# A change to a kernel

A Trainium2 kernel in Tile. Each change is traced through the code before it is run; then its result is given, and at the end why.

## The inputs

From the reference program:

~~~python
D_MODEL = 1024
BATCH = 1
SEQ = 1024
DEPTH = 2
N_MIXERS = 2
HG_HEADS = 8
HG_DK = D_MODEL // HG_HEADS
HG_DV = D_MODEL // HG_HEADS
HG_KDIM = HG_HEADS * HG_DK
HG_VDIM = HG_HEADS * HG_DV
HG_CHUNK = 64
N_HGRN = (DEPTH + 1) // 2
LRU_WIDTH = D_MODEL
LRU_BLOCKS = 4
LRU_BW = LRU_WIDTH // LRU_BLOCKS
CONV_WIDTH = 4
LRU_C = 8.0
N_LRU = DEPTH // 2
D_FF = ((8 * D_MODEL // 3 + 255) // 256) * 256
EPS = 1e-6
kernel_name = "hgrn2_rglru_interleaved_trunk"
_drawn_inputs = setup_inputs
def setup_inputs(seed: int = 0) -> dict:
    key = jax.random.key(seed)
    ks = jax.random.split(key, 24)
    f32 = jnp.float32
    D = D_MODEL
    def nrm(k, shape, fan_in):
        return jax.random.normal(k, shape, f32) * (fan_in ** -0.5)
    x = jax.random.normal(ks[0], (BATCH, SEQ, D), f32)
    norm_mix = 1.0 + 0.02 * jax.random.normal(ks[1], (DEPTH, D), f32)
    norm_ffn = 1.0 + 0.02 * jax.random.normal(ks[2], (DEPTH, D), f32)
    norm_final = 1.0 + 0.02 * jax.random.normal(ks[3], (D,), f32)
    hgrn_w_in = nrm(ks[4], (N_HGRN, D, 2 * HG_KDIM + 2 * HG_VDIM), D)
    hgrn_lb = 0.1 * jax.random.normal(ks[5], (N_HGRN + 1, HG_KDIM), f32)
    hgrn_norm = 1.0 + 0.02 * jax.random.normal(ks[6], (N_HGRN, HG_DV), f32)
    hgrn_w_out = nrm(ks[7], (N_HGRN, HG_VDIM, D), HG_VDIM)
    lru_w_in = nrm(ks[8], (N_LRU, D, 2 * LRU_WIDTH), D)
    lru_conv_w = nrm(ks[9], (N_LRU, CONV_WIDTH, LRU_WIDTH), CONV_WIDTH)
    lru_conv_b = 0.01 * jax.random.normal(ks[10], (N_LRU, LRU_WIDTH), f32)
    lru_wa = nrm(ks[11], (N_LRU, LRU_BLOCKS, LRU_BW, LRU_BW), LRU_BW)
    lru_ba = 0.01 * jax.random.normal(ks[12], (N_LRU, LRU_WIDTH), f32)
    lru_wx = nrm(ks[13], (N_LRU, LRU_BLOCKS, LRU_BW, LRU_BW), LRU_BW)
    lru_bx = 0.01 * jax.random.normal(ks[14], (N_LRU, LRU_WIDTH), f32)
    a0 = jax.random.uniform(ks[15], (N_LRU, LRU_WIDTH), f32, 0.9, 0.999)
    s = a0 ** (1.0 / LRU_C)
    lru_lambda = jnp.log(s) - jnp.log1p(-s)
    lru_w_out = nrm(ks[16], (N_LRU, LRU_WIDTH, D), LRU_WIDTH)
    ffn_w_in = nrm(ks[17], (DEPTH, D, 2 * D_FF), D)
    ffn_w_out = nrm(ks[18], (DEPTH, D_FF, D), D_FF)
    return {"x": x, "norm_mix": norm_mix, "norm_ffn": norm_ffn, "norm_final": norm_final,
            "hgrn_w_in": hgrn_w_in, "hgrn_lb": hgrn_lb, "hgrn_norm": hgrn_norm, "hgrn_w_out": hgrn_w_out,
            "lru_w_in": lru_w_in, "lru_conv_w": lru_conv_w, "lru_conv_b": lru_conv_b,
            "lru_wa": lru_wa, "lru_ba": lru_ba, "lru_wx": lru_wx, "lru_bx": lru_bx,
            "lru_lambda": lru_lambda, "lru_w_out": lru_w_out,
            "ffn_w_in": ffn_w_in, "ffn_w_out": ffn_w_out}
def setup_inputs(seed=0):
    import zlib
    import numpy as np
    out = dict(_drawn_inputs(seed))
    spreads = {}
    factors = {'norm_ffn': 2.933,
     'norm_final': 27.164,
     'hgrn_lb': 6.736,
     'hgrn_norm': 4.136,
     'lru_ba': 200.0,
     'lru_bx': 64.0,
     'lru_conv_b': 8.0,
     'lru_wa': 3.044}
    for name, (base, spread) in spreads.items():
        noise = np.random.default_rng([zlib.crc32(name.encode()), seed]).standard_normal(out[name].shape)
        drawn = base * np.exp(spread * noise) if base else spread * noise
        out[name] = __import__('jax').numpy.asarray(drawn.astype(out[name].dtype))
    for name, factor in factors.items():
        out[name] = (out[name] * factor).astype(out[name].dtype)
    return out
~~~

## The kernel

This version passes the check below. Parts that the changes do not touch are left out, as marked.

~~~python
import math
from contextlib import ExitStack
import concourse.bass as bass
import concourse.tile as tile
from concourse import mybir
from concourse.masks import make_identity
from concourse._compat import with_exitstack
F32 = mybir.dt.float32
F32R = mybir.dt.float32r
I32 = mybir.dt.int32
U8 = mybir.dt.uint8
AF = mybir.ActivationFunctionType
ALU = mybir.AluOpType
P = 128
H = 512
EPS = 1e-6
GELU_C = 0.7978845608028654
N_ST, N_OUT = 7000.0, 1500.0
BLO = "010"
DELAY = {
    "n10": (7000.0, 3000.0),
    "n11": (6400.0, 2500.0),
    "n20": (7000.0, 3000.0),
    "n21": (7000.0, 3000.0),
    "n30": (8300.0, 3650.0),
    "n31": (3900.0, 4450.0),
}
TAILS = (1, 3)
GRP = 4
LASTO = ((0, 0), None, (1, 0), None, (0, 1), (1, 1))
G_PL = 5500.0
LATE = 1
LASTC = 2
N_F, N_G = 2000.0, 2000.0
XC = 8, 0
Q1, Q2, Q3, Q4 = 4000.0, 600.0, 9000.0, 4
W_AT = (4, 6)
AHEAD = 3
NBT = 1
BT = ("F", "slab")
WL = "01000"
G_LV, G_PK, G_PU, G_PO, LAG = 1300.0, 1000.0, 1500.0, 5500.0, 1000.0
# ... lines 43 to 66 left out
):
    nc = tc.nc
    _, S, D = x.shape
    KT = D // P
    NHALF = S // H
    CPH = H // P
    DFF = ffn_w_out.shape[1]
    NH = hgrn_w_in.shape[2] // (4 * P)
    NB = lru_wa.shape[1]
    cp = ctx.enter_context(tc.tile_pool(name="const", bufs=1))
    sp = ctx.enter_context(tc.tile_pool(name="work", bufs=2))
    ps = ctx.enter_context(tc.tile_pool(name="psum", bufs=8, space=bass.MemoryType.PSUM))
    dp = ctx.enter_context(tc.tile_pool(name="spill", bufs=1, space=bass.MemoryType.DRAM))
    keep = tc.keep_in_program_order
    fix = [True]
    def ordered(f):
        def g(*args, **kwargs):
            ins = f(*args, **kwargs)
            return keep(ins) if fix[0] else ins
        return g
    tt = ordered(nc.vector.tensor_tensor)
    ts = ordered(nc.vector.tensor_scalar)
    stt = ordered(nc.vector.scalar_tensor_tensor)
# ... lines 90 to 93 left out
    BUFS = {"slab": 57, "x": 16, "raw": 6, "whi": 6, "wlo": 6, "F": 1}
    def t2k(tag, name, dtype=F32):
        return sp.tile([P, H], dtype, tag=tag, name=name, bufs=BUFS.get(tag, 2))
    def slab(name, dtype=F32):
        return t2k("slab", name, dtype)
    def psb(name):
        return ps.tile([P, H], F32, tag="p", name=name, bufs=8)
    def pe(ins):
        return keep(ins)
    ident = cp.tile([P, P], F32, name="ident")
    make_identity(nc, ident[:])
    ones = cp.tile([P, P], F32, name="ones")
    nc.vector.memset(ones[:], 1.0)
    identi = cp.tile([P, P], U8, name="identi")
    nc.vector.tensor_copy(identi[:], ident[:])
    masks = {}
    def make_mask(m):
# ... lines 111 to 125 left out
        mi = cp.tile([P, P], U8, name=f"mask{m}")
# ... lines 127 to 129 left out
    xd = {(d, half): dp.tile([P, H], F32, name=f"xd{d}_{half}") for half in range(NHALF) for d in range(KT)}
    def half_of(d, half):
        if (d, half) not in xT:
            xT[d, half] = t2k("x", f"xT{d}_{half}")
        return xT[d, half][:]
    def put_away(d, half):
        nc.sync.dma_start(xd[d, half][:], half_of(d, half))
        del xT[d, half]
    def bring_back(ds, half):
        for d in ds:
            keep(nc.sync.dma_start(half_of(d, half), xd[d, half][:]))
    xr, sq0 = {}, {}
    def load_x(half, d):
        xr[half, d] = slab(f"xr{half}_{d}")
        dma(
            xr[half, d][:].rearrange("p (c f) -> p c f", f=P),
            x[0, half * H : (half + 1) * H, d * P : (d + 1) * P].rearrange("(c p) f -> p c f", p=P),
        )
    def turn_x(half, d):
        pt = psb(f"ptx{half}_{d}")
        for i in range(CPH):
            pe(nc.tensor.transpose(pt[:, i * P : (i + 1) * P], xr[half, d][:, i * P : (i + 1) * P], ident[:]))
        return pt
    def square_x(half, d):
        sq = t2k("A" if d else "u", f"sqx{half}_{d}")
        act(sq[:], xr[half, d][:], AF.Square)
        if d:
            keep(nc.gpsimd.tensor_tensor(sq0[half][:], sq0[half][:], sq[:], ALU.add))
        else:
            sq0[half] = sq
    def factors_x(half):
        st = sp.tile([P, CPH], F32, tag="st0", name=f"st0_{half}")
        sq = sq0[half][:].rearrange("p (c f) -> p c f", f=P)
        keep(nc.vector.tensor_reduce(st[:], sq, mybir.AxisListType.X, ALU.add))
        rs = cp.tile([P, CPH], F32, name=f"rsx{half}")
        vcopy(rs[:], rsqrt(f"n0{half}", st[:], 1.0 / D, CPH))
        return rs[:]
    def split(name, src, tag="slab", lo_engine=None, kept=False):
        hi = t2k({"slab": "slab", "w": "whi"}[tag], f"hi_{name}", F32R)
        lo = t2k({"slab": "slab", "w": "wlo"}[tag], f"lo_{name}", F32R)
        act(hi[:], src, AF.Copy)
        ins = (lo_engine.tensor_tensor if lo_engine else tt)(lo[:], src, hi[:], ALU.subtract)
        if kept:
            keep(ins)
        return hi, lo
    def halves(name, src, lo_engine=None):
        hi, lo = slab(f"hi_{name}", F32R), slab(f"lo_{name}", F32R)
        act(hi[:], src, AF.Copy)
        sub = (lo_engine or nc.vector).tensor_tensor
        return (hi, lo), lambda: keep(sub(lo[:], src, hi[:], ALU.subtract))
    def load(name, src):
        raw = t2k("raw", f"raw_{name}")
        w = raw[:]
        if len(src.shape) == 3:
            w = w.rearrange("p (k f) -> p k f", k=src.shape[1])
        dma(w, src)
        return raw[:]
    def w_cols(name, w, c0, tag="w", lo_engine=None):
        src = w[:, c0 : c0 + P].rearrange("(k p) f -> p k f", p=P)
        raws = [load(f"{name}_{j}", src[:, 4 * j : 4 * j + 4, :]) for j in range(KT // 4)]
        res = []
        for j, raw in enumerate(raws):
            hi, lo = split(f"{name}_{j}", raw, tag, lo_engine)
            res += [(hi[:, k * P : (k + 1) * P], lo[:, k * P : (k + 1) * P]) for k in range(4)]
        return res
    def w_row(name, w, r, lo_engine=None, tag="w"):
        raws = [load(f"{name}_{j}", w[r : r + P, j * H : (j + 1) * H]) for j in range(D // H)]
        res = []
        for j, raw in enumerate(raws):
            hi, lo = split(f"{name}_{j}", raw, tag, lo_engine)
            res += [(hi[:, k * P : (k + 1) * P], lo[:, k * P : (k + 1) * P]) for k in range(4)]
        return res
    clock = [0.0]
    jobs, cores = [], []
    def step(c):
        try:
            c[1] = clock[0] + next(c[0])
        except StopIteration:
            (cores if c in cores else jobs).remove(c)
    def tick(ns):
        clock[0] += ns
        for c in jobs[:]:
            if c[1] <= clock[0]:
                step(c)
        for c in cores[:2]:
            if c[1] <= clock[0]:
                step(c)
    def start(gen):
        c = [gen, clock[0]]
        jobs.append(c)
        return c
    def finish(c):
        while c in jobs:
            step(c)
    def gemm(pt, ops, first=True, last=True, skip=False, ns=648):
        n = len(ops)
        for i, ((wh, wl), (xh, xl)) in enumerate(ops):
            st = (first and i == 0, last and i == n - 1)
            pe(mm(pt, wh, xh, start=st[0], stop=False, skip_group_check=skip))
            pe(mm(pt, wh, xl, start=False, stop=False, skip_group_check=skip))
            pe(mm(pt, wl, xh, start=False, stop=st[1], skip_group_check=skip))
            tick(ns)
    def rsqrt(name, src, scale, n):
        m = sp.tile([P, n], F32, tag="rs_m", name=f"rm_{name}")
        ts(m[:], src, scale, EPS, ALU.mult, ALU.add)
        yi = sp.tile([P, n], I32, tag="rs_i", name=f"ri_{name}")
        ts(yi[:], m[:].bitcast(I32), -0.5, 1597463007.0, ALU.mult, ALU.add)
        y = yi[:].bitcast(F32)
        for it in range(3):
            a = sp.tile([P, n], F32, tag="rs_a", name=f"ra_{name}_{it}")
            yn = sp.tile([P, n], F32, tag="rs_y", name=f"ry_{name}_{it}")
# ... lines 241 to 244 left out
        return y
    def norm_stats(name, half):
        acc = t2k("u", f"acc_{name}")
        act(acc[:], half_of(0, half), AF.Square)
        for d in range(1, KT):
            sq = t2k("A", f"sq_{name}_{d}")
            act(sq[:], half_of(d, half), AF.Square)
            tt(acc[:], acc[:], sq[:], ALU.add)
        yield DELAY[name][0]
        st = psb(f"st_{name}")
        for i in range(CPH):
            pe(mm(st[:, i : i + 1], acc[:, i * P : (i + 1) * P], ones[:, 0:1], start=True, stop=True))
        return rsqrt(name, st[:, :CPH], 1.0 / D, CPH)
    def row_scale(name, rs, n_bc):
        dg = sp.tile([P, CPH, P], F32, tag="slab", name=f"dg_{name}", bufs=BUFS["slab"])
        tt(
            dg[:],
            ident[:].unsqueeze(1).to_broadcast([P, CPH, P]),
            rs.unsqueeze(2).to_broadcast([P, CPH, P]),
            ALU.mult,
        )
        yield n_bc
        bc = psb(f"bc_{name}")
        for i in range(CPH):
            pe(mm(bc[:, i * P : (i + 1) * P], ones[:], dg[:, i, :], start=True, stop=True))
        return bc
    hn = {}
    def norm_half(name, wname, wi, half):
        nm = f"{name}{half}"
        rs = yield from norm_stats(nm, half)
        bc = yield from row_scale(nm, rs, DELAY[nm][1])
        hn[half] = []
        for d in range(KT):
            h = slab(f"hf_{nm}_{d}")
            stt(h[:], half_of(d, half), pc(wname, wi * KT + d), bc[:], ALU.mult, ALU.mult)
            hi, lo = split(f"hn_{nm}_{d}", h[:], lo_engine=nc.gpsimd if d % 2 else None)
            hn[half].append((hi[:], lo[:]))
            yield 0.0
    sops = {}
    def norm_strassen(name, wname, wi, half):
        nm = f"{name}{half}"
        rs = yield from norm_stats(nm, half)
        bc = yield from row_scale(nm, rs, DELAY[nm][1])
        K2 = KT // 2
        def normed(d):
            h = slab(f"hs_{nm}_{d}")
            ins = stt(h[:], half_of(d, half), pc(wname, wi * KT + d), bc[:], ALU.mult, ALU.mult)
            if half:
                keep(ins)
            put_away(d, half)
            return h
        if half == 0:
            sops["f"] = []
            for d in range(KT):
                h = normed(d)
                sops["f"].append(h)
                key = "11" if d < K2 else "21"
                sops.setdefault(key, []).append(split(f"b_{nm}_{d}", h[:], lo_engine=nc.gpsimd))
            return
        b11, b21 = sops["f"][:K2], sops["f"][K2:]
        pool = nc.gpsimd.tensor_tensor
        b12, t = [], []
        def part(key, j, src, on_pool=False):
            r, low = halves(f"{key}_{nm}_{j}", src[:], nc.gpsimd if on_pool else None)
            def end():
                low()
                sops.setdefault(key, []).append(r)
            return end
        def step_22(j):
            t.append(normed(K2 + j))
            return part("22", j, t[j])
        def step_12(j):
            b12.append(normed(j))
        def step_t3(j):
            keep(tt(t[j][:], t[j][:], b12[j][:], ALU.subtract))
            return part("t3", j, t[j])
        def step_t2(j):
            keep(tt(t[j][:], t[j][:], b11[j][:], ALU.add))
            return part("t2", j, t[j])
        low = None
        steps = [(step_22, j) for j in range(K2)]
        steps += [s for j in range(K2) for s in ((step_12, j), (step_t3, j))]
        steps += [(step_t2, j) for j in range(K2)]
        for f, j in steps:
            nxt = f(j)
            yield 0.0
            if nxt is None:
                continue
            if low:
                low()
            low = nxt
        low()
        yield 0.0
        for j in range(K2):
            pool(b11[j][:], b12[j][:], b11[j][:], ALU.subtract)
            pool(b21[j][:], t[j][:], b21[j][:], ALU.subtract)
        for key, v in (("t1", b11), ("t4", b21)):
            for j in range(K2):
                part(key, j, v[j], key == "t4")()
                yield 0.0
    def hn_ops(ws, half):
        return list(zip(ws, hn[half]))
    def add_x(d, half, po):
        xs = half_of(d, half)
        tt(xs, xs, po[:], ALU.add)
    rates = []
    def lower_bounds():
        lbm, lb0, lb1, omlb = small("lbm"), small("lb0"), small("lb1"), small("omlb")
        tt(lbm[:], pcs("lb", 0, KT), pcs("lb", KT, KT), ALU.max)
        tt(lb0[:], pcs("lb", 0, KT), lbm[:], ALU.subtract)
        tt(lb1[:], pcs("lb", KT, KT), lbm[:], ALU.subtract)
        act(lb0[:], lb0[:], AF.Exp)
        act(lb1[:], lb1[:], AF.Exp)
        tt(lb0[:], lb0[:], lb1[:], ALU.add)
        nc.vector.reciprocal(lb0[:], lb0[:])
        tt(omlb[:], lb1[:], lb0[:], ALU.mult)
        return omlb
    def hgrn(norms, after):
        w_in, w_out = hgrn_w_in[0], hgrn_w_out[0]
        KD = NH * P
        operand, side, second, factors, raws = norms
        ws0, omlb = [], []
        ats = [sp.tile([P, CPH, P], F32, tag="slab", name=f"at{i}", bufs=BUFS["slab"]) for i in range(2)]
        n_at = [0]
        state = {}
        def core(h, half, hd, qt, ft, kt, vt, sink, flags):
            nm = f"{h}_{half}"
            ct = lambda a, c: a[:, c * P : (c + 1) * P]
            at = ats[n_at[0] % 2]
            n_at[0] += 1
            lv = psb(f"lv0_{nm}")
            for c in range(CPH):
                pe(mm(ct(lv, c), ct(kt, c), ct(qt, c), start=True, stop=True))
            nc.vector.copy_predicated(
                at[:], identi[:].unsqueeze(1).to_broadcast([P, CPH, P]), lv[:].rearrange("p (c t) -> p c t", t=P)
# ... lines 380 to 460 left out
            ss = sp.tile([P, CPH], F32, tag="ss", name=f"ss_{nm}")
# ... lines 462 to 482 left out
        def drain(n=0):
            while len(cores) > n:
                step(cores[0])
        def drain_tail(n=0):
            for c in cores[: max(len(cores) - n, 0)]:
                while c in cores and not c[2]["tail"]:
                    step(c)
        def value_split(hp, j, raw, lo_engine=None):
            hi, lo = split(f"v{hp}_{j}", raw, "w", lo_engine, bool(lo_engine))
            return [(hi[:, k * 2 * P : (k + 1) * 2 * P], lo[:, k * 2 * P : (k + 1) * 2 * P]) for k in range(2)]
        def value_weights(hp):
            raws = [value_load(hp, j) for j in range(KT // 2)]
            return [w for j, raw in enumerate(raws) for w in value_split(hp, j, raw)]
        def values_out(hp, half, c2, pv):
            vt = slab(f"vt_{hp}_{half}_{c2}")
            for cc in range(2):
                q = slice(cc * 2 * P, (cc + 1) * 2 * P)
                c = 2 * c2 + cc
                act(vt[:, q], pv[:, q], AF.Copy, scale=factors.get(factors.rs, half)[:, c : c + 1])
            return vt
# ... lines 503 to 525 left out
        def values(hp, half, wv):
            vt = []
            for c2 in range(CPH // 2):
                pv = psb(f"pv_{hp}_{half}_{c2}")
                for cc in range(2):
                    t = slice((2 * c2 + cc) * P, (2 * c2 + cc + 1) * P)
                    ops = [((xh[:, t], xl[:, t]), w) for (xh, xl), w in zip(hn[half], wv)]
                    gemm(pv[:, cc * 2 * P : (cc + 1) * 2 * P], ops, ns=327)
                if c2 == 0 and hp:
                    drain_tail(1 - half)
                vt.append(values_out(hp, half, c2, pv))
            return vt
# ... lines 538 to 540 left out
            def projected(n, w, o):
                pt = psb(f"p{n}_{nm}")
                gemm(pt[:], hn_ops(w, half))
                tt(o[:], pt[:], factors.get(factors.bc, half)[:], ALU.mult)
            def silu(o, name):
                sg = t2k("A", f"sg_{name}")
                act(sg[:], o[:], AF.Sigmoid)
                tt(o[:], o[:], sg[:], ALU.mult)
                return o
# ... lines 550 to 563 left out
            def gate():
                gt = slab(f"g_{nm}")
                projected("g", wg, gt)
                if not late:
                    drain(1)
                flags["g"] = silu(gt, f"g{nm}")
# ... lines 570 to 575 left out
        def out_w(hp, j, tag="w"):
            res = []
            for h in (2 * hp, 2 * hp + 1):
                hi, lo = split(f"ho{h}_{j}", load(f"ho{h}_{j}", w_out[h * P : (h + 1) * P, j * H : (j + 1) * H]), tag, nc.gpsimd)
                res.append((hi, lo))
            return res
        def out_half(hps, j, wss, hf):
            G = H // P
# ... lines 584 to 596 left out
        def out_pair(hp, j, ws, halves=range(NHALF)):
            for hf in halves:
                out_half([hp], j, [ws], hf)
# ... lines 600 to 636 left out
        for args in last:
            out_pair(*args, [0])
        n0 = start(after(0))
        for args in last:
# ... lines 641 to 663 left out
    def lru(norms, after):
        w_in, w_out = lru_w_in[0], lru_w_out[0]
        TB = lru_wa.shape[2] // P
        W = NB * TB * P
        tails, carry = {}, {}
        nhz, ncz = rates
        def conv_half(n, half, ws):
            res = []
            for i in range(TB):
# ... lines 673 to 683 left out
                if half + 1 < NHALF:
                    tails[c] = sp.tile([P, 3], F32, tag="tail", name=f"tail_{nm}")
# ... lines 686 to 688 left out
        def conv_w(n):
            return [w_cols(f"u{n * TB + i}", w_in, W + (n * TB + i) * P, "w", nc.gpsimd) for i in range(TB)]
        def gelu_w(c, tag="w"):
            return w_cols(f"y{c}", w_in, c * P, tag, nc.gpsimd)
        def gelu2(c, half, wy):
            nm = f"{c}_{half}"
            py = psb(f"py_{nm}")
            gemm(py[:], hn_ops(wy, half))
            y2 = slab(f"y2_{nm}")
            act(y2[:], py[:], AF.Square, scale=math.sqrt(0.044715))
            stt(y2[:], y2[:], 1.0, py[:], ALU.add, ALU.mult)
            act(y2[:], y2[:], AF.Tanh, scale=GELU_C)
            stt(y2[:], y2[:], 1.0, py[:], ALU.add, ALU.mult)
            return y2
        def recur(n, ucs, y2s, res, hold):
# ... lines 704 to 707 left out
            for half in range(NHALF):
# ... lines 709 to 735 left out
                for i in range(TB):
# ... lines 737 to 747 left out
                    if half + 1 < NHALF:
                        carry[c] = sp.tile([P, 1], F32, tag="carry", name=f"carry_{nm}")
# ... lines 750 to 754 left out
        def mixed(n, i, half, y2s, res, hold):
            y2 = y2s[i, half]
            stt(y2[:], hold[i, half][:], 0.5, y2[:], ALU.mult, ALU.mult)
            res[i, half] = split(f"my{n * TB + i}_{half}", y2[:])
        def project(n, my, ws, halves=range(NHALF)):
            for d in range(KT):
                for hf in halves:
                    po = psb(f"po_l{n}_{d}_{hf}")
                    ms = [my[i, hf] for i in range(len(ws))]
                    gemm(po[:], [(w[d], (m[0][:], m[1][:])) for w, m in zip(ws, ms)])
                    add_x(d, hf, po)
        def project_w(n, tag="w"):
            return [w_row(f"lo{n}_{i}", w_out, (n * TB + i) * P, nc.gpsimd, tag) for i in range(TB)]
# ... lines 768 to 821 left out
        for d0 in range(0, KT, GRP):
            pos = [psb(f"po_l_{d0 + i}_1") for i in range(GRP)]
            for part, m, w in ((0, prev, ws), (1, my, wl)):
                for i in range(GRP):
                    ops = [(wt[d0 + i], (m[k, 1][0][:], m[k, 1][1][:])) for k, wt in enumerate(w)]
                    gemm(pos[i][:], ops, part == 0, part == 1, True)
            for i in range(GRP):
                add_x(d0 + i, 1, pos[i])
        return [n0, start(after(1))]
    def ffn(l, norms, after):
        w_in, w_out = ffn_w_in[l], ffn_w_out[l]
        NF = DFF // P
        K2 = KT // 2
        add = nc.gpsimd.tensor_tensor
        spilled = lambda n: [dp.tile([P, H], F32, name=f"{n}d{l}_{j}") for j in range(NF // 2)]
        hd = {k: spilled(f"h{k}") for k in ("b11", "b21", "b22", "t1", "t2", "t3", "t4")}
        wd = {k: spilled(f"w{k}") for k in ("s1", "s2", "s3", "s4")}
        def products(pts, name, srcs, op, first=True, w_lo=None):
            ws = [split(f"{name}_{i}", src, "w", w_lo) for i, src in enumerate(srcs)]
            for k in range(K2):
                q = slice(k * P, (k + 1) * P)
                while len(sops.get(op, ())) <= k:
                    step(norms[1])
                for pt, (hi, lo) in zip(pts, ws):
                    xh, xl = sops[op][k]
                    gemm(pt[:], [((hi[:, q], lo[:, q]), (xh[:], xl[:]))], first and k == 0, True, True)
        def product(pt, name, src, op, first=True):
            products([pt], name, [src], op, first)
        def quarter(f, up, j):
            src = w_in[j * D // 2 : (j + 1) * D // 2, up * DFF + f * P : up * DFF + (f + 1) * P]
            return load(f"fi{l}_{f}_{up}_{j}", src.rearrange("(k p) f -> p k f", p=P))
        def begin(f, c11=None):
            nm = f"{l}_{f}"
            c11 = c11 or t2k("x", f"c11_{nm}")
            a11, a12 = quarter(f, 0, 0), quarter(f, 0, 1)
            pa, pb = psb(f"pa_{nm}"), psb(f"pb_{nm}")
            w_lo = nc.gpsimd if f < 3 and BLO[f] == "1" else None
            products([pa], f"a11_{nm}", [a11], "11", True, w_lo)
            products([pb], f"a12_{nm}", [a12], "21", True, w_lo)
            act(c11[:], pa[:], AF.Copy)
            tt(c11[:], c11[:], pb[:], ALU.add)
            act(c11[:], c11[:], AF.Silu)
            return a11, a12, pa, c11
        def sums(f, a11, a12):
            a21, a22 = quarter(f, 1, 0), quarter(f, 1, 1)
            s1, s2 = t2k("D", f"s1_{l}_{f}")[:], t2k("E", f"s2_{l}_{f}")[:]
            add(s1, a21, a22, ALU.add)
            add(s2, s1, a11, ALU.subtract)
            add(a12, a12, s2, ALU.subtract)
            add(a11, a11, a21, ALU.subtract)
            return s1, s2, a11, a12, a22
        hidden, later = {}, []
        def spill(where, t):
            nc.sync.dma_start(where[:], t)
        def store(f, half, t):
            key = f"b{f % 2 + 1}{2 - half}"
            hidden[f, half] = t
            if key != "b12":
                spill(hd[key][f // 2], t[:])
            if (f ^ 1, half ^ 1) in hidden and len([k for k in hidden if k[0] // 2 == f // 2]) == 4:
                later.append((x_sums, f // 2))
        def x_sums(j):
            b12, b11, b22, b21 = [hidden.pop((f, half))[:] for f in (2 * j, 2 * j + 1) for half in range(2)]
            add(b11, b12, b11, ALU.subtract)
            spill(hd["t1"][j], b11)
            add(b12, b22, b12, ALU.subtract)
            spill(hd["t3"][j], b12)
            add(b22, b22, b11, ALU.subtract)
            spill(hd["t2"][j], b22)
            add(b21, b21, b22, ALU.subtract)
            spill(hd["t4"][j], b21)
        def w_sums(j):
            a = {}
            for r in range(2):
                for c in range(2):
                    a[r, c] = t2k("x", f"da{l}_{j}_{r}{c}")
                    src = w_out[(2 * j + c) * P : (2 * j + c + 1) * P, r * H : (r + 1) * H]
                    nc.sync.dma_start(a[r, c][:], src)
            a11, a12, a21, a22 = [a[k][:] for k in ((0, 0), (0, 1), (1, 0), (1, 1))]
            add(a22, a21, a22, ALU.add)
            spill(wd["s1"][j], a22)
            add(a21, a11, a21, ALU.subtract)
            spill(wd["s3"][j], a21)
            add(a11, a22, a11, ALU.subtract)
            spill(wd["s2"][j], a11)
            add(a12, a12, a11, ALU.subtract)
            spill(wd["s4"][j], a12)
        def sums_due():
            while later:
                f, j = later.pop(0)
                f(j)
        def rest(f, a11, a12, pa, c11, then=None):
            nm = f"{l}_{f}"
            s1, s2, s3, s4, a22 = sums(f, a11, a12)
            if then:
                then()
            pc_, pd = psb(f"pc_{nm}"), psb(f"pd_{nm}")
            product(pa, f"s2_{nm}", s2, "t2", False)
            sums_due()
            u2 = t2k("x", f"u2_{nm}")
            act(u2[:], pa[:], AF.Copy)
            product(pc_, f"s1_{nm}", s1, "t1")
            product(pa, f"s3_{nm}", s3, "t3", False)
            u3 = t2k("u", f"u3_{nm}")
            act(u3[:], pa[:], AF.Copy)
            c22 = t2k("u", f"c22_{nm}")
            tt(c22[:], u3[:], pc_[:], ALU.add)
            product(pd, f"a22_{nm}", a22, "t4")
            tt(u3[:], u3[:], pd[:], ALU.subtract)
            tt(c11[:], c11[:], u3[:], ALU.mult)
            store(f, 0, c11)
            product(pc_, f"s4_{nm}", s4, "22", False)
            tt(u2[:], u2[:], pc_[:], ALU.add)
            act(u2[:], u2[:], AF.Silu)
            tt(u2[:], u2[:], c22[:], ALU.mult)
            store(f, 1, u2)
        def rest_pair(begun):
            F2 = range(len(begun))
            ss = [sums(f, *begun[f][:2]) for f in F2]
            banks = lambda n: [psb(f"{n}_{l}_{f}") for f in F2]
            col = lambda i: [t[i] for t in ss]
            p3, p7 = banks("p3"), banks("p7")
            products(p3, f"s4_{l}", col(3), "22", True, WLO[0])
            products(p7, f"s3_{l}", col(2), "t3", True, WLO[1])
            pas = [b[2] for b in begun]
            products(pas, f"s2_{l}", col(1), "t2", False, WLO[2])
            u2, u3 = [], []
            for f in F2:
                u2.append(t2k("x", f"u2_{l}_{f}"))
                u3.append(t2k("u", f"u3_{l}_{f}"))
                act(u2[f][:], pas[f][:], AF.Copy)
                tt(u3[f][:], u2[f][:], p7[f][:], ALU.add)
                tt(u2[f][:], u2[f][:], p3[f][:], ALU.add)
            p5, p4 = banks("p5"), banks("p4")
            products(p5, f"s1_{l}", col(0), "t1", True, WLO[3])
            for f in F2:
                tt(u2[f][:], u2[f][:], p5[f][:], ALU.add)
                act(u2[f][:], u2[f][:], AF.Silu)
                c22 = t2k("x", f"c22_{l}_{f}")
                tt(c22[:], u3[f][:], p5[f][:], ALU.add)
                tt(c22[:], c22[:], u2[f][:], ALU.mult)
                store(f, 1, c22)
            products(p4, f"a22_{l}", col(4), "t4", True, WLO[4])
            for f in F2:
                c11 = begun[f][3]
                tt(u3[f][:], u3[f][:], p4[f][:], ALU.subtract)
                tt(c11[:], c11[:], u3[f][:], ALU.mult)
                store(f, 0, c11)
        NJ, DG, TAIL = NF // 2, KT // 2, TAILS[l]
        sub, plus = ALU.subtract, ALU.add
        def fetch(name, src, tag="slab"):
            t = t2k(tag, f"ld_{name}")
            keep(nc.sync.dma_start(t[:], src))
            return t[:]
        def w_part(name, f, cols, tag="raw"):
            return fetch(name, w_out[f * P : (f + 1) * P, cols * H : (cols + 1) * H], tag)
        def pair(name, wsrc, xsrc, w_lo, tag):
            w = split(f"w{name}", wsrc, tag, w_lo)
            return w, split(f"x{name}", xsrc)
        def mul(pt, ops, first=False, tiles=range(DG), c=slice(0, H)):
            (wh, wl), (xh, xl) = ops
            for i in tiles:
                q = slice(i * P, (i + 1) * P)
                gemm(pt[i][:, c], [((wh[:, q], wl[:, q]), (xh[:, c], xl[:, c]))], first, True, True, c_ns(c))
        def c_ns(c):
            return 648.0 * (c.stop - c.start) / H
        def loads(r, j):
            nm = f"{l}_{r}_{j}"
            top, bot = 2 * j, 2 * j + 1
            if r == 0:
                tags = ("x", "x") if j < 2 else ("raw", "raw") if j < 3 else ("raw", "slab")
                a11, b11 = w_part(f"a11{nm}", top, 0, tags[0]), fetch(f"b11{nm}", hd["b11"][j][:], tags[1])
                return a11, b11, w_part(f"a12{nm}", bot, 0, tags[0]), fetch(f"b21{nm}", hd["b21"][j][:], tags[1])
            if r == 3:
                return w_part(f"a22{nm}", bot, 1), fetch(f"t4{nm}", hd["t4"][j][:])
            keys = (("s2", "t2"), ("s1", "t1")) if r == 1 else (("s3", "t3"), ("s4", "b22"))
            return [fetch(f"{k}{nm}", d[k][j][:], t) for ks in keys for k, d, t in zip(ks, (wd, hd), ("raw", "slab"))]
        def items(n, r, j, ld):
            nm = f"{l}_{r}_{j}"
            tag = "w" if r == 0 and j < 2 else "slab"
            first = pair(f"1{nm}", ld[0], ld[1], None if n < 4 else nc.gpsimd, tag)
            return first, pair(f"2{nm}", ld[2], ld[3], None, tag) if len(ld) > 2 else None
        def close_a(r):
            for i in range(DG):
                d, half = [(i, 1), (i, 0), (DG + i, 0), (DG + i, 1)][r]
                add_x(d, half, pa[i])
        def close_b(r):
            for i in range(DG):
                d, half = [(i, 1), (DG + i, 0), (i, 0)][r]
                add_x(d, half, pb[i])
        seq = [(r, j) for r in range(4) for j in range(NJ)]
        lds, its = {}, {}
        backs = {(0, 6): [(0, 1)], (1, 6): [(0, 0), (DG, 0)], (3, 4): [(DG, 1)]}
        def ahead(n, n_ld):
            if n in lds and n not in its:
                its[n] = items(n, *seq[n], lds[n])
            for m in range(n + 1, min(n + n_ld + 1, len(seq))):
                if m not in lds:
                    for d, half in backs.get(seq[m], ()):
                        bring_back(range(d, d + DG), half)
                    lds[m] = loads(*seq[m])
        WLO = [nc.gpsimd if c == "1" else None for c in WL]
        finish(norms[0])
        ex = [t2k(BT[i], f"c11_{l}_{2 + i}") for i in range(NBT)]
        begun = [begin(0), begin(1)] + [begin(2 + i, ex[i]) for i in range(NBT)]
        finish(norms[1])
        rest_pair(begun[:2])
        for f in range(2, 2 + NBT):
            rest(f, quarter(f, 0, 0), quarter(f, 0, 1), *begun[f][2:])
        made = []
        for f in range(2 + NBT, NF - 1):
            if f % 2 or f in (4, 8):
                later.append((w_sums, len(made)))
                made.append(f)
            rest(f, *begin(f))
        b0 = begin(NF - 1)
        for n in range(2):
            lds[n] = loads(*seq[n])
        rest(NF - 1, *b0, lambda: lds.update({2: loads(*seq[2])}))
        for n in range(2):
            its[n] = items(n, *seq[n], lds[n])
        sops.clear()
        pa, pb = [[psb(f"p{n}_{l}_{i}") for i in range(DG)] for n in "ab"]
        res = []
        late = None
        for n, (r, j) in enumerate(seq):
# ... lines 1048 to 1053 left out
            if n < len(seq) - TAIL:
                mul(pa, ia, n == 0)
            elif n == len(seq) - 1:
                NC = CPH // LASTC if l else CPH
                if l:
                    final_squares(1, range(DG), 0, CPH)
                for c0 in range(0, CPH, NC):
                    c = slice(c0 * P, (c0 + NC) * P)
                    for i in range(DG):
                        for m in range(TAIL):
                            mul(pa, its[n - TAIL + 1 + m][0], tiles=[i], c=c)
                        if l:
                            xs = half_of(DG + i, 1)[:, c]
                            tt(xs, xs, pa[i][:, c], ALU.add)
                    if l:
                        res.append(start(after(1, c0, NC, DG)))
            if late:
                rb, jb, ops = late
                mul(pb, ops, rb < 2 and jb == 0)
                if jb == NJ - 1:
                    close_b(rb)
                    if rb == 2:
                        res.append(start(after(0)))
            late = ib and (r, j, ib)
            if j == NJ - 1 and (l == 0 or r < 3):
                close_a(r)
        return res if l else res + [start(after(1))]
    accs = {}
    def final_squares(half, ds, c0, n):
        q = slice(c0 * P, (c0 + n) * P)
        if half not in accs:
            accs[half] = t2k("u", f"accf{half}")
        acc = accs[half][:, q]
        for d in ds:
            xs = half_of(d, half)[:, q]
            if d == 0:
                act(acc, xs, AF.Square)
            else:
                sq = t2k("A", f"sqf{half}_{d}_{c0}")[:, : n * P]
                act(sq, xs, AF.Square)
                if d == KT - 1:
                    accs[half, c0] = sq
                else:
                    tt(acc, acc, sq, ALU.add)
        for d in ds:
            xs = half_of(d, half)[:, q]
            act(xs, xs, AF.Copy, scale=pc("fin", d))
    def final(half, c0=0, n=CPH, first=0):
        nm = f"fin{half}_{c0}"
        final_squares(half, range(first, KT), c0, n)
# ... lines 1104 to 1110 left out
        rs = rsqrt(nm, st[:, :n], 1.0 / D, n)
# ... lines 1112 to 1147 left out
    mix = cp.tile([P, 2 * KT], F32, name="mix")
    nrows = sum(v.shape[0] for _, v in vecs)
    prm = cp.tile([P, nrows], F32, name="prm")
    col = {"mix": 0}
    def load_rows():
        r0 = 0
        for name, v in vecs:
            dma(rows[r0 : r0 + v.shape[0], :], v)
            col[name] = r0
            r0 += v.shape[0]
    def turn_rows(o, src, n):
        pt = psb("prm_ps")
        pe(nc.tensor.transpose(pt[:, :n], src[:n, :], ident[:n, :n]))
        vcopy(o[:, :n], pt[:, :n])
    def pc(name, i):
        t = mix if name == "mix" else prm
        return t[:, col[name] + i : col[name] + i + 1]
    def pcs(name, i, n):
        return prm[:, col[name] + i : col[name] + i + n]
    def small(name, n=KT):
        return cp.tile([P, n], F32, name=name)
    def value_load(hp, j):
        src = hgrn_w_in[0][:, 2 * NH * P + hp * 2 * P : 2 * NH * P + (hp + 1) * 2 * P]
        return load(f"v{hp}_{j}", src.rearrange("(k p) f -> p k f", p=P)[:, 2 * j : 2 * j + 2, :])
    class factors:
        rs, bc, job = {}, {}, None
        @staticmethod
        def get(which, half):
            while half not in which:
                step(factors.job)
            return which[half]
    hn.update({0: [], 1: []})
    def operand(half, d):
        pt = turn_x(half, d)
        hi, lo = slab(f"hi_x{half}_{d}", F32R), slab(f"lo_x{half}_{d}", F32R)
        act(hi[:], pt[:], AF.Copy, scale=pc("mix", d))
        stt(lo[:], pt[:], pc("mix", d), hi[:], ALU.mult, ALU.subtract)
        if d % 8 < XC[half]:
            vcopy(half_of(d, half), pt[:])
        else:
            act(half_of(d, half), pt[:], AF.Copy)
        hn[half].append((hi[:], lo[:]))
    def scales(half, n_bc):
        factors.rs[half] = factors_x(half)
        bc = yield from row_scale(f"n0{half}", factors.rs[half], n_bc)
        factors.bc[half] = slab(f"bc0_{half}")
        act(factors.bc[half][:], bc[:], AF.Copy)
    first_scales = scales(0, 0.0)
    def side(k):
        if k < 4:
            square_x(0, 2 * k)
            square_x(0, 2 * k + 1)
        else:
            square_x(1, 2 * k - 8)
            square_x(1, 2 * k - 7)
        if k == 5:
            next(first_scales)
    def second():
        yield Q1
        next(first_scales, None)
        turn_rows(prm, rows, nrows)
        for d in range(KT):
            operand(1, d)
            yield Q2
            if d == Q4:
                last = scales(1, 0.0)
                next(last)
        yield Q3
        next(last, None)
# ... lines 1217 to 1231 left out
_INS = [
# ... lines 1233 to 1236 left out
_OUTS = [((1, 1024, 1024), "float32")]
def kernel(**inputs):
# ... lines 1239 to 1244 left out
    arrays, args = {}, []
    for name in _INS:
        a = _np.ascontiguousarray(inputs[name])
        arrays[f"in_{name}_dram"] = a
        args.append(nc.dram_tensor(f"in_{name}_dram", a.shape, _mybir.dt.from_np(a.dtype), kind="ExternalInput").ap())
    for i, (shape, dtype) in enumerate(_OUTS):
        dt = _mybir.dt.from_np(_np.dtype(dtype))
        args.append(nc.dram_tensor(f"out_{i}_dram", shape, dt, kind="ExternalOutput").ap())
# ... lines 1253 to 1257 left out
~~~

## The check

Each version is built for the chip and then run in the instruction-level simulator with its race detector on. The run must end, and the outputs must be finite and agree with the reference within bounds. A version can fail by a data race, a semaphore race, a deadlock, NaN or inf, wrong values, a read of memory that it has not written, or a refusal by the build. The simulator fills memory that was never written with NaN and refuses most reads of bytes that still belong to an earlier tile. Tile gives a tile its slot at its first write; tiles of one tag take their slots in the order in which the code first writes them, while other ready work may be reordered; a deadlock over slots is found when the kernel is built. The race detector takes semaphore waits and drains, with what follows from them, as order. Queue order serves between TensorE's matmuls and transposes, except in the row-tile case below; on another engine it does not order a compute instruction's write after an earlier compute instruction's read, whatever the distance. It also counts as data races, when nothing orders them, two engines on one PSUM bank and 32-partition quadrant, reads included; two matmuls from different row tiles of one tiling mode into one bank and quadrant; and two Pool instructions in which different Q7 cores both read or both write the same 16 partitions, the cores being counted from each operand's start partition. A wait on an engine's compute instruction covers its earlier compute instructions. Most reads of SBUF or PSUM bytes last written under another tensor's name are refused, padding included.

## Change 1, to the kernel above

~~~diff
--- before.py
+++ after.py
@@ -18,12 +18,12 @@
 N_ST, N_OUT = 7000.0, 1500.0
 BLO = "010"
 DELAY = {
-    "n10": (7000.0, 3000.0),
-    "n11": (6400.0, 2500.0),
+    "n10": (16000.0, 4000.0),
+    "n11": (34000.0, 4000.0),
     "n20": (7000.0, 3000.0),
     "n21": (7000.0, 3000.0),
-    "n30": (8300.0, 3650.0),
-    "n31": (3900.0, 4450.0),
+    "n30": (16000.0, 4000.0),
+    "n31": (34000.0, 4000.0),
 }
 TAILS = (1, 3)
 GRP = 4
@@ -177,8 +177,8 @@
         act(hi[:], src, AF.Copy)
         sub = (lo_engine or nc.vector).tensor_tensor
         return (hi, lo), lambda: keep(sub(lo[:], src, hi[:], ALU.subtract))
-    def load(name, src):
-        raw = t2k("raw", f"raw_{name}")
+    def load(name, src, tag="raw"):
+        raw = t2k(tag, f"raw_{name}")
         w = raw[:]
         if len(src.shape) == 3:
             w = w.rearrange("p (k f) -> p k f", k=src.shape[1])
@@ -281,67 +281,75 @@
             hn[half].append((hi[:], lo[:]))
             yield 0.0
     sops = {}
+    rowf, rowjobs = {}, {}
+    def row_factor(half):
+        while half not in rowf:
+            step(rowjobs[half])
+        return rowf[half][:]
+    def row_factors(nm, half):
+        rs = yield from norm_stats(nm, half)
+        bc = yield from row_scale(nm, rs, DELAY[nm][1])
+        rowf[half] = t2k("B", f"bcs_{nm}")
+        act(rowf[half][:], bc[:], AF.Copy)
     def norm_strassen(name, wname, wi, half):
         nm = f"{name}{half}"
-        rs = yield from norm_stats(nm, half)
-        bc = yield from row_scale(nm, rs, DELAY[nm][1])
         K2 = KT // 2
-        def normed(d):
+        def scaled(d):
             h = slab(f"hs_{nm}_{d}")
-            ins = stt(h[:], half_of(d, half), pc(wname, wi * KT + d), bc[:], ALU.mult, ALU.mult)
-            if half:
-                keep(ins)
-            put_away(d, half)
+            act(h[:], half_of(d, half), AF.Copy, scale=pc(wname, wi * KT + d))
             return h
+        def stats():
+            rowjobs[half] = start(row_factors(nm, half))
+            step(rowjobs[half])
+            for d in range(KT):
+                put_away(d, half)
         if half == 0:
+            rowf.clear()
             sops["f"] = []
             for d in range(KT):
-                h = normed(d)
+                h = scaled(d)
                 sops["f"].append(h)
                 key = "11" if d < K2 else "21"
                 sops.setdefault(key, []).append(split(f"b_{nm}_{d}", h[:], lo_engine=nc.gpsimd))
+            stats()
             return
+            yield
         b11, b21 = sops["f"][:K2], sops["f"][K2:]
-        pool = nc.gpsimd.tensor_tensor
-        b12, t = [], []
+        b12, b22 = [], []
+        pool = lambda *args: keep(nc.gpsimd.tensor_tensor(*args))
         def part(key, j, src, on_pool=False):
             r, low = halves(f"{key}_{nm}_{j}", src[:], nc.gpsimd if on_pool else None)
             def end():
                 low()
                 sops.setdefault(key, []).append(r)
             return end
+        def step_t1(j):
+            b12.append(scaled(j))
+            pool(b11[j][:], b12[j][:], b11[j][:], ALU.subtract)
+            return part("t1", j, b11[j])
         def step_22(j):
-            t.append(normed(K2 + j))
-            return part("22", j, t[j])
-        def step_12(j):
-            b12.append(normed(j))
+            b22.append(scaled(K2 + j))
+            return part("22", j, b22[j])
+        def step_t2(j):
+            keep(tt(b11[j][:], b22[j][:], b11[j][:], ALU.subtract))
+            pool(b12[j][:], b22[j][:], b12[j][:], ALU.subtract)
+            return part("t2", j, b11[j])
         def step_t3(j):
-            keep(tt(t[j][:], t[j][:], b12[j][:], ALU.subtract))
-            return part("t3", j, t[j])
-        def step_t2(j):
-            keep(tt(t[j][:], t[j][:], b11[j][:], ALU.add))
-            return part("t2", j, t[j])
+            if j == 0:
+                stats()
+            return part("t3", j, b12[j])
+        def step_t4(j):
+            pool(b21[j][:], b11[j][:], b21[j][:], ALU.subtract)
+            return part("t4", j, b21[j], True)
         low = None
-        steps = [(step_22, j) for j in range(K2)]
-        steps += [s for j in range(K2) for s in ((step_12, j), (step_t3, j))]
-        steps += [(step_t2, j) for j in range(K2)]
-        for f, j in steps:
-            nxt = f(j)
-            yield 0.0
-            if nxt is None:
-                continue
-            if low:
-                low()
-            low = nxt
+        for f in (step_t1, step_22, step_t2, step_t3, step_t4):
+            for j in range(K2):
+                nxt = f(j)
+                yield 0.0
+                if low:
+                    low()
+                low = nxt
         low()
-        yield 0.0
-        for j in range(K2):
-            pool(b11[j][:], b12[j][:], b11[j][:], ALU.subtract)
-            pool(b21[j][:], t[j][:], b21[j][:], ALU.subtract)
-        for key, v in (("t1", b11), ("t4", b21)):
-            for j in range(K2):
-                part(key, j, v[j], key == "t4")()
-                yield 0.0
     def hn_ops(ws, half):
         return list(zip(ws, hn[half]))
     def add_x(d, half, po):
@@ -847,10 +855,10 @@
                     gemm(pt[:], [((hi[:, q], lo[:, q]), (xh[:], xl[:]))], first and k == 0, True, True)
         def product(pt, name, src, op, first=True):
             products([pt], name, [src], op, first)
-        def quarter(f, up, j):
+        def quarter(f, up, j, tag="raw"):
             src = w_in[j * D // 2 : (j + 1) * D // 2, up * DFF + f * P : up * DFF + (f + 1) * P]
-            return load(f"fi{l}_{f}_{up}_{j}", src.rearrange("(k p) f -> p k f", p=P))
-        def begin(f, c11=None):
+            return load(f"fi{l}_{f}_{up}_{j}", src.rearrange("(k p) f -> p k f", p=P), tag)
+        def begin(f, c11=None, saved=False):
             nm = f"{l}_{f}"
             c11 = c11 or t2k("x", f"c11_{nm}")
             a11, a12 = quarter(f, 0, 0), quarter(f, 0, 1)
@@ -858,12 +866,15 @@
             w_lo = nc.gpsimd if f < 3 and BLO[f] == "1" else None
             products([pa], f"a11_{nm}", [a11], "11", True, w_lo)
             products([pb], f"a12_{nm}", [a12], "21", True, w_lo)
-            act(c11[:], pa[:], AF.Copy)
-            tt(c11[:], c11[:], pb[:], ALU.add)
+            p1 = t2k("x", f"p1_{nm}") if saved else None
+            first = p1 or c11
+            act(first[:], pa[:], AF.Copy)
+            tt(c11[:], first[:], pb[:], ALU.add)
+            tt(c11[:], c11[:], row_factor(0), ALU.mult)
             act(c11[:], c11[:], AF.Silu)
-            return a11, a12, pa, c11
-        def sums(f, a11, a12):
-            a21, a22 = quarter(f, 1, 0), quarter(f, 1, 1)
+            return a11, a12, p1 or pa, c11
+        def sums(f, a11, a12, tag="raw"):
+            a21, a22 = quarter(f, 1, 0), quarter(f, 1, 1, tag)
             s1, s2 = t2k("D", f"s1_{l}_{f}")[:], t2k("E", f"s2_{l}_{f}")[:]
             add(s1, a21, a22, ALU.add)
             add(s2, s1, a11, ALU.subtract)
@@ -910,20 +921,26 @@
             while later:
                 f, j = later.pop(0)
                 f(j)
-        def rest(f, a11, a12, pa, c11, then=None):
+        def rest(f, a11, a12, pa, c11, then=None, saved=False):
             nm = f"{l}_{f}"
+            p1, pa = (pa, psb(f"pe_{nm}")) if saved else (None, pa)
+            def evict(o):
+                if p1:
+                    tt(o[:], p1[:], pa[:], ALU.add)
+                else:
+                    act(o[:], pa[:], AF.Copy)
             s1, s2, s3, s4, a22 = sums(f, a11, a12)
             if then:
                 then()
             pc_, pd = psb(f"pc_{nm}"), psb(f"pd_{nm}")
-            product(pa, f"s2_{nm}", s2, "t2", False)
+            product(pa, f"s2_{nm}", s2, "t2", saved)
             sums_due()
             u2 = t2k("x", f"u2_{nm}")
-            act(u2[:], pa[:], AF.Copy)
+            evict(u2)
             product(pc_, f"s1_{nm}", s1, "t1")
             product(pa, f"s3_{nm}", s3, "t3", False)
             u3 = t2k("u", f"u3_{nm}")
-            act(u3[:], pa[:], AF.Copy)
+            evict(u3)
             c22 = t2k("u", f"c22_{nm}")
             tt(c22[:], u3[:], pc_[:], ALU.add)
             product(pd, f"a22_{nm}", a22, "t4")
@@ -932,41 +949,44 @@
             store(f, 0, c11)
             product(pc_, f"s4_{nm}", s4, "22", False)
             tt(u2[:], u2[:], pc_[:], ALU.add)
+            tt(u2[:], u2[:], row_factor(1), ALU.mult)
             act(u2[:], u2[:], AF.Silu)
             tt(u2[:], u2[:], c22[:], ALU.mult)
             store(f, 1, u2)
         def rest_pair(begun):
             F2 = range(len(begun))
-            ss = [sums(f, *begun[f][:2]) for f in F2]
+            ss = [sums(f, *begun[f][:2], "x" if f else "raw") for f in F2]
             banks = lambda n: [psb(f"{n}_{l}_{f}") for f in F2]
             col = lambda i: [t[i] for t in ss]
-            p3, p7 = banks("p3"), banks("p7")
-            products(p3, f"s4_{l}", col(3), "22", True, WLO[0])
-            products(p7, f"s3_{l}", col(2), "t3", True, WLO[1])
             pas = [b[2] for b in begun]
+            p5, p3 = banks("p5"), banks("p3")
+            products(p5, f"s1_{l}", col(0), "t1", True, WLO[0])
+            products(p3, f"s4_{l}", col(3), "22", True, WLO[1])
             products(pas, f"s2_{l}", col(1), "t2", False, WLO[2])
-            u2, u3 = [], []
+            u2, u5, c12 = [], [], []
             for f in F2:
-                u2.append(t2k("x", f"u2_{l}_{f}"))
-                u3.append(t2k("u", f"u3_{l}_{f}"))
+                for ts_, n in ((u2, "u2"), (u5, "u5"), (c12, "c12")):
+                    ts_.append(t2k("x", f"{n}_{l}_{f}"))
                 act(u2[f][:], pas[f][:], AF.Copy)
-                tt(u3[f][:], u2[f][:], p7[f][:], ALU.add)
-                tt(u2[f][:], u2[f][:], p3[f][:], ALU.add)
-            p5, p4 = banks("p5"), banks("p4")
-            products(p5, f"s1_{l}", col(0), "t1", True, WLO[3])
+                tt(u5[f][:], u2[f][:], p5[f][:], ALU.add)
+                tt(c12[f][:], u5[f][:], p3[f][:], ALU.add)
+            p7 = banks("p7")
+            products(p7, f"s3_{l}", col(2), "t3", True, WLO[3])
             for f in F2:
-                tt(u2[f][:], u2[f][:], p5[f][:], ALU.add)
-                act(u2[f][:], u2[f][:], AF.Silu)
-                c22 = t2k("x", f"c22_{l}_{f}")
-                tt(c22[:], u3[f][:], p5[f][:], ALU.add)
-                tt(c22[:], c22[:], u2[f][:], ALU.mult)
-                store(f, 1, c22)
+                tt(u2[f][:], u2[f][:], p7[f][:], ALU.add)
+                tt(u5[f][:], u5[f][:], p7[f][:], ALU.add)
+            p4 = banks("p4")
             products(p4, f"a22_{l}", col(4), "t4", True, WLO[4])
             for f in F2:
+                tt(u2[f][:], u2[f][:], p4[f][:], ALU.subtract)
                 c11 = begun[f][3]
-                tt(u3[f][:], u3[f][:], p4[f][:], ALU.subtract)
-                tt(c11[:], c11[:], u3[f][:], ALU.mult)
+                tt(c11[:], c11[:], u2[f][:], ALU.mult)
                 store(f, 0, c11)
+            for f in F2:
+                tt(c12[f][:], c12[f][:], row_factor(1), ALU.mult)
+                act(c12[f][:], c12[f][:], AF.Silu)
+                tt(c12[f][:], c12[f][:], u5[f][:], ALU.mult)
+                store(f, 1, c12[f])
         NJ, DG, TAIL = NF // 2, KT // 2, TAILS[l]
         sub, plus = ALU.subtract, ALU.add
         def fetch(name, src, tag="slab"):
@@ -1001,14 +1021,19 @@
             tag = "w" if r == 0 and j < 2 else "slab"
             first = pair(f"1{nm}", ld[0], ld[1], None if n < 4 else nc.gpsimd, tag)
             return first, pair(f"2{nm}", ld[2], ld[3], None, tag) if len(ld) > 2 else None
+        def close(name, d, half, pt, c=slice(0, H)):
+            y = t2k("D" if d % 2 else "E", f"y{name}{l}_{d}_{half}_{c.start}")
+            tt(y[:, c], pt[:, c], row_factor(half)[:, c], ALU.mult)
+            xs = half_of(d, half)[:, c]
+            tt(xs, xs, y[:, c], ALU.add)
         def close_a(r):
             for i in range(DG):
                 d, half = [(i, 1), (i, 0), (DG + i, 0), (DG + i, 1)][r]
-                add_x(d, half, pa[i])
+                close("a", d, half, pa[i])
         def close_b(r):
             for i in range(DG):
                 d, half = [(i, 1), (DG + i, 0), (i, 0)][r]
-                add_x(d, half, pb[i])
+                close("b", d, half, pb[i])
         seq = [(r, j) for r in range(4) for j in range(NJ)]
         lds, its = {}, {}
         backs = {(0, 6): [(0, 1)], (1, 6): [(0, 0), (DG, 0)], (3, 4): [(DG, 1)]}
@@ -1023,11 +1048,11 @@
         WLO = [nc.gpsimd if c == "1" else None for c in WL]
         finish(norms[0])
         ex = [t2k(BT[i], f"c11_{l}_{2 + i}") for i in range(NBT)]
-        begun = [begin(0), begin(1)] + [begin(2 + i, ex[i]) for i in range(NBT)]
+        begun = [begin(0), begin(1)] + [begin(2 + i, ex[i], True) for i in range(NBT)]
         finish(norms[1])
         rest_pair(begun[:2])
         for f in range(2, 2 + NBT):
-            rest(f, quarter(f, 0, 0), quarter(f, 0, 1), *begun[f][2:])
+            rest(f, quarter(f, 0, 0), quarter(f, 0, 1), *begun[f][2:], saved=True)
         made = []
         for f in range(2 + NBT, NF - 1):
             if f % 2 or f in (4, 8):
@@ -1063,8 +1088,7 @@
                         for m in range(TAIL):
                             mul(pa, its[n - TAIL + 1 + m][0], tiles=[i], c=c)
                         if l:
-                            xs = half_of(DG + i, 1)[:, c]
-                            tt(xs, xs, pa[i][:, c], ALU.add)
+                            close("a", DG + i, 1, pa[i], c)
                     if l:
                         res.append(start(after(1, c0, NC, DG)))
             if late:
~~~

### Trace

1. Hunks, in the diff's order.
   - `DELAY`: longer first clock delays for n10, n11, n30, n31.
   - `load`/`quarter`: gain a tag argument.
   - `norm_strassen`: operands are scaled only by the norm weight. The row factor goes to a side job `row_factors`, kept in tag `"B"` (2 slots of 2 KiB). The order of the T operands changes.
   - `begin`, `rest`: `c11` and `u2` are multiplied by `row_factor`. Block 2 saves P1 in an `"x"` tile and frees its bank.
   - `rest_pair`: products reordered, new `"x"` tiles u5, c12 and one a22.
   - `close`: replaces `add_x` for the down projection, with y in tags `"D"`/`"E"`.

2. Is the algebra right? `step_t1` writes b11 = b12 - b11, which is T1. `step_t2` writes b11 = b22 - b11, which is T2, and b12 = b22 - b12, which is T3. `step_t4` writes b21 = T2 - b21, which is T4. The removed code formed the same four by other routes. In `rest_pair`, u2 = P1+P6 and u5 = u2+P5. Then c12 = u5+P3, after which P7 is added to u2 and u5, and P4 is subtracted from u2. That leaves u2 = C21, u5 = C22, c12 = C12. The signs agree with `rest`, which computes the same outputs one block at a time.

3. Is the row factor applied once to gate, up and output? The gate takes it before `AF.Silu`: `row_factor(0)` on c11, `row_factor(1)` on u2 and c12. Up stays unscaled, so hidden lacks one factor of r per token. The down projection is linear and mixes columns only inside its Strassen sums. Each `close` adds a term to one output (d, half) and multiplies it by that half's factor. The last tile for l = 1 also uses `close("a", DG + i, 1, pa[i], c)`, and `close_a` skips r = 3 there. Every term is scaled exactly once.

4. Do the delayed `low()` calls read overwritten sources? T1's low for j = 3 is issued after `step_22(0)`, before `step_t2(0)` overwrites any b11. The low of "22" for j = 3 follows `step_t2(0)` but reads b22[3], which nothing overwrites. T2's last low follows `step_t3(0)` and reads b11[3], only read by `step_t4`. T3's low for j = 3 follows `step_t4(0)`, which writes b21[0], another tile. All lows see the intended value.

5. Does `"slab"` (57) hold? Before half 1: 16 operands of "11" and "21", plus 8 sources, is 24. T1 adds 12, giving 36. "22" adds 12, giving 48. T2 adds 8 and frees 4 b22, giving 52. In T3 hi is first written in `part` and lo in `low()`. The count runs 53, 54, then 55 and back to 54 as b12[0] frees, 55, 56, 55, and at j = 3 it goes 56, 57, 56. At `step_t4(0)` the pool op is b11[0]'s last read: 55, then hi 56, then T3's low 57, then 56. Trips 1 to 3 cycle 55, 56, 57, 56, and the final low peaks at 57 and ends at 56. The peak is exactly 57, and it fits.

6. Can the side job's `dg` slab break that count? n10's `dg` appears at latest in `row_factor(0)` of `begin(0)`, after 8 gemm ticks. The norm job has then advanced about 8 steps, to about 48 slabs. `stats()` for half 1 runs at `step_t3(0)`, and the 34000 ns delay is about 52 ticks of 648. The remaining 8 steps need 8 ticks, and `finish(norms[1])` precedes the only early call, `row_factor(1)` at the end of `rest_pair`. So n11's `dg` becomes tile 57 beside 56 persistent ones.

7. Tag `"u"` has 2 slots, and `acc` of n11 stays in one until its stats matmuls. Can `rest(2)`, with u3 and c22 both live, starve? `rest_pair` now puts u5 and c12 in `"x"`, and its `row_factor(1)` emits those matmuls before `rest(2)`. The slot is released by instructions earlier in the code.

8. Tag `"x"` (16): half 1 holds 8 until `stats()` puts them away. `begin` adds c11_0, c11_1 and p1_2 (c11_2 sits in `"F"`), making 11. In `rest_pair` the 8 are gone: 3 + 1 (a22) + 6 = 10. Tag `"raw"` (6): a11, a12 of blocks 0 and 1, a22_0 and a21_1 make 6. The seventh, a22_1, is what moved to `"x"`. This matters because the first product, s1, needs a22_1 before any split frees a raw.

9. PSUM: pas 2, p5 2, p3 2, plus `st` or `bc` of the side job, is 7 of 8 banks. p7 comes after pas, p5 and p3 have been read into SBUF. In `rest` with `saved`, the new bank `pe_` gets `first=True` on s2, so its bits are cleared at the start. `evict` adds p1 in SBUF to one PSUM input, legal since only one tensor input is in PSUM. The skill's PSUM page allows a synchronised read mid-group, which the first eviction, into `u2`, needs.

10. Is x read before `put_away` deletes it? Both halves call `scaled` for all eight d first. `step(rowjobs[half])` then emits every Square in `norm_stats` up to its yield, and only then does the `put_away` loop run. Half 0 used to emit its stats on its first step too, so x must already be complete there. `return` followed by `yield` keeps the function a generator. No job steps itself: the row job is a separate generator.

11. Does `rowf` carry a stale factor? `rowf.clear()` runs when layer 1's half 0 norm starts in `lru`, after layer 0's closes have been emitted. `row_factor` steps the new job until the key exists. `y[:, c]` is written and read over the same columns.

12. Does the store order matter? Half 0 is now stored first in `rest_pair`. The trigger needs four entries and the opposite one present, so it fires once, at (1, 1).

13. Half 0's 24 slabs are now asked for at the first tick after `start(after(0))`, while the mixer's tail is open. The lines showing the tail's slabs are partly left out. The printed last operands of `lru` are `prev`, `my`, `ws` and `wl`: 8 operand tiles and at most 16 weight tiles, so 24 + 24 = 48 stays under 57. Whether tag `"B"` has other users or is new space is also in unseen lines, so the space total cannot be formed. `rowf` frees in order with its closes.

14. Weighing: no fault was established. The riskiest new accesses are the slab allocations peaking at exactly 57, closed by `pool(b21[j][:], b11[j][:], b21[j][:], ALU.subtract)` freeing b11[j] before the hi tile. The residual risk is slots or space in tags whose users are not printed. The forecast is a pass.

Verdict before the run: it passes the check (chance of passing: 79 in 100).

### Result

The version passed the check.

## Why change 1 passed

A near version deadlocked:

~~~text
DeadlockException: Deadlock detected!
Tile raw_fi0_1_1_1_6445 (needed by I-6446, InstDMACopy from kernel.py::84) is waiting for a slot of tag 'raw' of pool 'work' (bufs=6); all of that tag's slots are held by raw_fi0_0_0_0_6155, raw_fi0_0_0_1_6157, raw_fi0_0_1_1_6435, raw_fi0_1_0_0_6255, raw_fi0_1_0_1_6257, raw_fi0_1_1_0_6443.
If the tiles on a line above must be live at the same time, raise bufs= for their tag or give some of them another tag.
  line 1277, in kernel: with _tile.TileContext(nc) as tc:
~~~

From that version to this one:

~~~diff
--- before.py
+++ after.py
@@ -178,6 +178,6 @@
         sub = (lo_engine or nc.vector).tensor_tensor
         return (hi, lo), lambda: keep(sub(lo[:], src, hi[:], ALU.subtract))
-    def load(name, src):
-        raw = t2k("raw", f"raw_{name}")
+    def load(name, src, tag="raw"):
+        raw = t2k(tag, f"raw_{name}")
         w = raw[:]
         if len(src.shape) == 3:
@@ -856,7 +856,7 @@
         def product(pt, name, src, op, first=True):
             products([pt], name, [src], op, first)
-        def quarter(f, up, j):
+        def quarter(f, up, j, tag="raw"):
             src = w_in[j * D // 2 : (j + 1) * D // 2, up * DFF + f * P : up * DFF + (f + 1) * P]
-            return load(f"fi{l}_{f}_{up}_{j}", src.rearrange("(k p) f -> p k f", p=P))
+            return load(f"fi{l}_{f}_{up}_{j}", src.rearrange("(k p) f -> p k f", p=P), tag)
         def begin(f, c11=None, saved=False):
             nm = f"{l}_{f}"
@@ -874,6 +874,6 @@
             act(c11[:], c11[:], AF.Silu)
             return a11, a12, p1 or pa, c11
-        def sums(f, a11, a12):
-            a21, a22 = quarter(f, 1, 0), quarter(f, 1, 1)
+        def sums(f, a11, a12, tag="raw"):
+            a21, a22 = quarter(f, 1, 0), quarter(f, 1, 1, tag)
             s1, s2 = t2k("D", f"s1_{l}_{f}")[:], t2k("E", f"s2_{l}_{f}")[:]
             add(s1, a21, a22, ALU.add)
@@ -956,5 +956,5 @@
         def rest_pair(begun):
             F2 = range(len(begun))
-            ss = [sums(f, *begun[f][:2]) for f in F2]
+            ss = [sums(f, *begun[f][:2], "x" if f else "raw") for f in F2]
             banks = lambda n: [psb(f"{n}_{l}_{f}") for f in F2]
             col = lambda i: [t[i] for t in ss]
~~~

The tightest place is the `"raw"` tag, 6 slots, in `rest_pair`. By then `a11` and `a12` of blocks 0 and 1 are four live tiles. `a21` of block 0 is free after its two adds, but `a22` of block 0 and `a21` of block 1 stay, which makes six. `a22` of block 1 is the seventh. The near version's message names exactly those six as holders and `raw_fi0_1_1_1` as waiting.

None can go. The new order opens with `products(p5, f"s1_{l}", col(0), "t1", True, WLO[0])`. Splitting `s1` of block 0 reads a tile of tag `"D"` and frees no raw. Splitting `s1` of block 1 needs `add(s1, a21, a22, ALU.add)`, hence the waiting load. The splits that would free `a12` stand later in the code, and tiles of one tag, here `whi` and `wlo`, take their slots in the order in which the code first writes them.

`ss = [sums(f, *begun[f][:2], "x" if f else "raw") for f in F2]` moves the seventh tile to `"x"`, where ten of 16 slots suffice. In the kernel before the change `s4` came first: its block 0 split reads `a12` of block 0 and frees that slot. The deciding rule, a slot wait that can never end, comes from the message and the check's slot rule.

On a chip. No chip run of this version is shown, and a pass in the simulator leaves that open.

The trace in hindsight. The forecast was right. Step 8 decided it: it counted six raws, named `a22_1` as the seventh and gave the reason, that `s1` needs it "before any split frees a raw". The near version's message matches tile for tile.

One remark of step 10 is false, without effect on the forecast: the bare `yield` after `return` is not what keeps `norm_strassen` a generator, since the `yield 0.0` in its loop does that already. Recounted: the slab peak is 57, ending at 7 × 4 × 2 = 56; `"x"` is 3 + 1 + 6 = 10; PSUM is 7 of 8.

Step 13 rested on left-out lines, for the mixer's tail slabs and for tag `"B"`. The pass settles that both fit as built, as well as the residual doubt over unseen tag users. Step 14 ranked the slab peak as riskiest; the one place shown to break is the raw tag of step 8.

To carry over. When products are reordered over tiles loaded into a full tag, check whether the first consumer still frees a slot before it needs the next load. Count the tag's live tiles at that load.
